# A change to a kernel

A Trainium2 kernel in raw Bass for eight cores. Each change is traced through the code before it is run; then its result is given, and at the end why.

## The inputs

From the reference program:

~~~python
D_MODEL = 1024
BATCH = 2
SEQ = 8192
DEPTH = 1
MIX_WIDTH = D_MODEL
ATTN_WIDTH = MIX_WIDTH // 2
SSM_WIDTH = MIX_WIDTH - ATTN_WIDTH
HEAD_DIM = 64
N_Q_HEADS = ATTN_WIDTH // HEAD_DIM
N_KV_HEADS = 2
KV_GROUP = N_Q_HEADS // N_KV_HEADS
WINDOW = 128
BLOCK = 128
ROPE_THETA = 500000.0
ROT_DIM = HEAD_DIM // 4
SSM_GROUP_CH = 16
N_SSM_GROUPS = SSM_WIDTH // SSM_GROUP_CH
SSM_STATE = 64
DT_MIN = 0.001
DT_MAX = 0.1
D_FF = 128 * ((8 * D_MODEL // 3 + 127) // 128)
CONV_WIDTH = 3
NORM_EPS = 1e-5
Q_COLS = N_Q_HEADS * HEAD_DIM
KV_COLS = N_KV_HEADS * HEAD_DIM
IN_COLS = Q_COLS + 2 * KV_COLS + SSM_WIDTH
MASK_VALUE = -1e30
def setup_inputs(seed: int = 0) -> dict:
    key = jax.random.key(seed)
    ks = jax.random.split(key, 28)
    f32 = jnp.float32
    nrm = lambda k, shape, s: jax.random.normal(k, shape, f32) * s
    gain = lambda k, shape: 1.0 + 0.01 * jax.random.normal(k, shape, f32)
    L_, G, P, C = DEPTH, N_SSM_GROUPS, SSM_STATE, SSM_GROUP_CH
    x = jax.random.normal(ks[0], (BATCH, SEQ, D_MODEL), f32)
    lam_im = math.pi * jnp.broadcast_to(jnp.arange(P, dtype=f32), (L_, G, P)) + 0.01 * jax.random.normal(ks[6], (L_, G, P), f32)
    log_step = jax.random.uniform(ks[7], (L_, G), f32, math.log(DT_MIN), math.log(DT_MAX))
    return {
        "x": x,
        "ln1_g": gain(ks[1], (L_, D_MODEL)),
        "w_in": nrm(ks[2], (L_, D_MODEL, IN_COLS), D_MODEL ** -0.5),
        "b_in": nrm(ks[3], (L_, IN_COLS), 0.02),
        "sinks": nrm(ks[4], (L_, N_Q_HEADS), 1.0),
        "lam_re": -0.5 + 0.01 * jax.random.normal(ks[5], (L_, G, P), f32),
        "lam_im": lam_im,
        "log_step": log_step,
        "ssm_b_re": nrm(ks[8], (L_, G, P, C), (2 * C) ** -0.5),
        "ssm_b_im": nrm(ks[9], (L_, G, P, C), (2 * C) ** -0.5),
        "ssm_c_re": nrm(ks[10], (L_, G, C, P), (2 * P) ** -0.5),
        "ssm_c_im": nrm(ks[11], (L_, G, C, P), (2 * P) ** -0.5),
        "ssm_d": nrm(ks[12], (L_, G, C), 1.0),
        "w_glu": nrm(ks[13], (L_, SSM_WIDTH, SSM_WIDTH), SSM_WIDTH ** -0.5),
        "b_glu": nrm(ks[14], (L_, SSM_WIDTH), 0.02),
        "g_attn": gain(ks[15], (L_, ATTN_WIDTH)),
        "g_ssm": gain(ks[16], (L_, SSM_WIDTH)),
        "w_out": nrm(ks[17], (L_, MIX_WIDTH, D_MODEL), MIX_WIDTH ** -0.5),
        "ln2_g": gain(ks[18], (L_, D_MODEL)),
        "w_up": nrm(ks[19], (L_, D_MODEL, 2 * D_FF), D_MODEL ** -0.5),
        "conv_w": nrm(ks[20], (L_, CONV_WIDTH, 2 * D_FF), CONV_WIDTH ** -0.5),
        "conv_b": nrm(ks[21], (L_, 2 * D_FF), 0.02),
        "w_down": nrm(ks[22], (L_, D_FF, D_MODEL), D_FF ** -0.5),
        "lnf_g": gain(ks[23], (D_MODEL,)),
    }
~~~

## The kernel

This version passes the check below. Parts that the changes do not touch are left out, as marked.

~~~python
import math
from contextlib import ExitStack
import numpy as np
import ml_dtypes
import concourse.bass as bass
import concourse.mybir as mybir
from concourse.bass_utils import run_bass_kernel_spmd
F32 = mybir.dt.float32
I32 = mybir.dt.int32
BF = mybir.dt.bfloat16
AF = mybir.ActivationFunctionType
ALU = mybir.AluOpType
AX = mybir.AxisListType
D = 1024
SEQ = 8192
QT = 2048
NH = 8
G = 32
DFF = 2816
NFC = DFF // 128
EPS = 1e-5
PI = math.pi
TWO_PI = 2.0 * math.pi
NTOK = QT + 128
NPT = 2560
class Counts:
    def __init__(self, known):
        self.n = {}
        self.value = {}
        self.known = known
    def up(self, name, event, by=1):
        self.n[name] = self.n.get(name, 0) + by
        self.value[name, event] = self.n[name]
        return by
    def of(self, name, event):
        return 1 if self.known is None else self.known.value[name, event]
    def last(self, name):
        return 1 if self.known is None else self.known.n[name]
SEMS = """consts memo w_in0 w_in1 w_in2 w_in3 w_in4 w_in5 w_vec w_pool x_in0 x_in1 x_in2 sq ln rstd hn hn_tp hnT u_acc u_out
z_tp z_act z_vec z_edge acc rope_in0 rope_in1 rope_a rope_b rope_add v_out v_tiles
ssm_in prep_v prep_a lb_b lb_a lb_x lb_tp lb pw_keep
score mx neg expo esk esk_exp den rden pT pt0 pt1 pv att att_sq att_ln att_rstd att_hn att_tp att_mix
# ... lines 43 to 48 left out
PH_A = ("w_vec w_pool sq ln rstd hn hn_tp hnT u_acc u_out z_tp z_act z_vec z_edge acc rope_a rope_b rope_add v_out v_tiles "
        "prep_v prep_a lb_b lb_a lb_x lb_tp lb pw_keep score mx neg expo esk esk_exp den rden pT pt0 pt1 pv att att_sq "
        "att_ln att_rstd att_hn att_tp att_mix").split()
PH_P = "cl_b cl_a cl ly2 kt kt_out t_zero t_put".split()
PH_C = ("arg ang sin absv cos decay coef bu_pre pre swap state st_copy bu rot_v rot_sum scan rot y_acc y_out gelu "
        "g_out y_in y_in0 y_in1 y_in2 y_in3 y_bf y_bf1 w_glu w_out").split()
PH_D = ("glu gate gated gsq gss gms gcol gstd grs mix_s proj res res_sq res_std "
        "res_rstd res_hn res_tp hn2T hs_out0 hs_out1 hs_out2 hs_out3").split()
PH_E = "wu up evac tap silu act_out wd".split()
NT = 64
NJ = 257
NA = 40
WIN = (4, 5, 6, 7, 3, 2, 1, 0)
def build_program(known):
    nc = bass.Bass("TRN2", target_bir_lowering=False)
    cnt = Counts(known)
    def din(name, shape, dt=F32):
        return nc.dram_tensor(name, list(shape), dt, kind="ExternalInput").ap()
# ... lines 67 to 100 left out
    out_d = nc.dram_tensor("out", [QT, D], F32, kind="ExternalOutput").ap()
    hs_d = nc.dram_tensor("hs", [QT, D], F32, kind="Internal").ap()
    gs_d = nc.dram_tensor("gs", [128, G, NJ], F32, kind="Internal").ap()
    es = ExitStack()
    psum = es.enter_context(nc.psum_tensor("psum", [128, 8, 512], F32))
# ... lines 106 to 108 left out
    sem = {s: es.enter_context(nc.semaphore(s)) for s in SEMS}
    def at(name, event):
        return sem[name], cnt.of(name, event)
    def end(name):
        return sem[name], cnt.last(name)
    def up(name, event, by=1):
        return sem[name], cnt.up(name, event, by)
    base = (nc.sbuf_base + 31) // 32 * 32
    top = [0]
    def f32(name, n):
        t = nc.alloc_sbuf_tensor_at(name, [128, n], F32, offset=base + 4 * top[0])
        top[0] += (n + 7) // 8 * 8
        return t[:]
    def bf(name, n):
        t = nc.alloc_sbuf_tensor_at(name, [128, n], BF, offset=base + 4 * top[0])
        top[0] += (n // 2 + 7) // 8 * 8
        return t[:]
# ... lines 126 to 144 left out
    CONSTS = [(ident_b, identb_d), (g1, g1_d), (flags, flags_d), (bub, bub_d), (ball, ball_d), (swapj, swapj_d), (maskt, mask_d), (sinkb, sink_d), (sgn, sgn_d), (dsk, dsk_d),
              (jcol, jcol_d), (bglu, bglu_d), (gmix, gmix_d), (cw, cw_d), (cb, cb_d)]
    R_Z = top[0]
# ... lines 148 to 152 left out
    R_Q = top[0]
    qTt = bf("qT", 4 * 17 * 128).rearrange("p (c t) -> p c t", c=4)
    R_K = top[0]
    kTt = bf("kT", 18 * 128)
    Vt = bf("V", 18 * 128).rearrange("p (j n) -> p j n", j=18)
    R_A = top[0]
# ... lines 159 to 164 left out
    R_T = top[0]
# ... lines 166 to 172 left out
    R_END = top[0]
# ... lines 174 to 177 left out
    def block(c, k):
        top[0] = R_Z + (c * 3 + k) * 1024
# ... lines 180 to 195 left out
    SSM_IN = [(pr["lre"], lre_d), (pr["lim"], lim_d), (pr["dt"], lstep_d)] + [
        (t.rearrange("p g c -> p (g c)"), d) for t, d in [(bs1, bs1_d), (bs2, bs2_d)]]
    top[0] = R_T
    LB = [bf(f"LB{i}", G * 128).rearrange("p (g n) -> p g n", g=G) for i in range(3)]
    btb = bf("btb", 512).rearrange("p (g c) -> p g c", g=G)
    R_W = top[0]
# ... lines 202 to 217 left out
    TT = bf("TT", G * 128).rearrange("p (g n) -> p g n", g=G)
# ... lines 219 to 223 left out
    CL = bf("CL", G * 144).rearrange("p (g n) -> p g n", g=G)
# ... lines 225 to 233 left out
    AB = f32("AB", 16)
# ... lines 235 to 244 left out
    R_H = top[0]
# ... lines 246 to 273 left out
    def by_token(t):
        return t.rearrange("p (t j) -> p j t", t=8)
# ... lines 276 to 298 left out
    UP = [(0, 410), (410, 410), (820, 410), (1230, 410), (1640, 408)]
    GC = [(0, 52), (52, 52), (104, 51), (155, 51), (206, 51)]
    def own_tile(n):
        return (0, 8) if n == 0 else (8 + 128 * (n - 1), 128)
    def bc16(t):
        return t.unsqueeze(2).to_broadcast([128, G, 16])
    WCH = [(ch, i % 6) for i, ch in enumerate((6, 7, 8, 9, 4, 14, 0, 10, 1, 11, 2, 12, 3, 13, 5))]
    def jobs(w):
        if w == 5:
            return [("r", 0, 4), ("v", 0, 5), ("r", 0, 0), ("r", 0, 1), ("t", 0, 0), ("r", 0, 2), ("r", 0, 3)]
        if w > 5:
            return [("r", 0, cj) for cj in range(5)] + [("v", 0, 5)] + [("r", 1, cj) for cj in range(4)] + [("v", 1, 5), ("r", 1, 4), ("t", 0, 0)]
        return []
    def rope_table(w, h):
        return (0, 256) if w == 5 else (256 + (w - 6) * 1024 + h * 512, 512)
    def rope_cols(w, h, cj):
        if cj == 5:
            lo, nb, nt = (4 * h, 128, 4) if w > 5 else (0, 32, 8)
            return lambda hn, dc: hn[:, dc, lo:lo + nt, 128 - nb:128], nb * nt, by_place(vT[:, 0:8 * nb])[:, lo:lo + nt, :], nt, nb
        if w == 5 and cj == 4:
            return lambda hn, dc: hn[:, dc, :, 96:128], 256, by_place(kTt[:, 0:256]), 8, 32
        if w == 5:
            return lambda hn, dc: hn[:, dc, :, 112:128], 128, by_place(qTt[:, cj, 0:128]), 8, 16
        n0 = (w - 6) * 8
        dst = qTt[:, cj, (1 + n0) * 128:(9 + n0) * 128] if cj < 4 else kTt[:, (2 + n0) * 128:(10 + n0) * 128]
        return lambda hn, dc: hn[:, dc, 4 * h:4 * h + 4, :], 512, by_place(dst)[:, 4 * h:4 * h + 4, :], 4, 128
    def by_place(t):
        return t.rearrange("p (b t) -> p t b", t=8)
    def v_tiles(w):
        return slice(0, 2) if w == 5 else slice(2 + (w - 6) * 8, 10 + (w - 6) * 8)
    def z_place(k):
        w, c = WIN[k // 4], k % 4
        if w < 6:
            return Zp[:, c, w // 2, :, w % 2 * 128:w % 2 * 128 + 128]
        return Zo[:, 8 * c:8 * c + 8, 1 + (w - 6) * 128:129 + (w - 6) * 128]
# ... lines 334 to 373 left out
    PLAN = list(order())
    assert PLAN.count(("early", 22)) == 1 and NT - NA >= 22
    def u_bank(t):
        return 6 + t % 2 if t < NA else 6
    acc_user = []
    tp_user = []
    for step, n in PLAN:
# ... lines 381 to 390 left out
        if step == "job":
            w, kind, h, cj = n
            acc_user += [("rope_a", (w, h, cj)), ("rope_b", (w, h, cj))] if kind == "r" else [("v_out" if kind == "v" else "v_tiles", (w, h))]
    acc_at = {u: k for k, u in enumerate(acc_user)}
    tp_at = {u: k for k, u in enumerate(tp_user)}
    rope_order = [k for s, k in acc_user if s == "rope_a"]
    last_acc = len(acc_user) - 1
    def h_buf(s):
        return s % 2 if s < 5 else 0
    def win_part(ch):
        c = ch - 6 if 6 <= ch < 10 else ch if ch < 6 else ch - 4
        return (winu if 6 <= ch < 10 else winq)[:, :, c * 128:(c + 1) * 128]
    def v4(t):
        return t.rearrange("p (g t c) -> p g t c", g=8, t=8)
    def lb_factors(n, second):
        gs = slice(n % 4 * 8, n % 4 * 8 + 8)
        return (pw[n // 4][second][:, gs, 7::-1].unsqueeze(3).to_broadcast([128, 8, 8, 16]),
                (bt, bt2)[second][:, gs, :].unsqueeze(2).to_broadcast([128, 8, 8, 16]))
    def cl_factors(c, second):
        gs = slice(c * 8, c * 8 + 8)
        return (pwk[second][:, gs, :].unsqueeze(3).to_broadcast([128, 8, 9, 16]),
                (cs1, cs2)[second][:, gs, :].unsqueeze(2).to_broadcast([128, 8, 9, 16]))
    def yq(g, n):
        return zq[:, g // 8, g % 8 * NJ:(g % 8 + n) * NJ].rearrange("p (g j) -> p g j", g=n)
    def angles(e, k):
        x, ki = C1[k % 2], S1[k % 2]
        e.wait_ge(*at("arg", (k, 7)))
        if k >= 2:
            e.wait_ge(*at("rot", (4 * k - 5, 1)))
        e.tensor_scalar(ki.bitcast(I32), x, 1.0 / TWO_PI, None, ALU.mult).then_inc(*up("ang", (k, 1)))
        e.wait_ge(*at("ang", (k, 1)))
        e.scalar_tensor_tensor(x, ki.bitcast(I32), -TWO_PI, x, ALU.mult, ALU.add).then_inc(*up("ang", (k, 2)))
        e.wait_ge(*at("ang", (k, 2)))
        e.tensor_scalar(x, x, PI, -PI, ALU.min, ALU.max).then_inc(*up("ang", (k, 3)))
    def pe(e):
        e.wait_ge(*end("consts"))
        def tp_bank(event):
            k = tp_at[event]
            if k >= 2:
                e.wait_ge(*at(*tp_user[k - 2]))
            return psb[4 + k % 2]
        def turn(t):
            e.wait_ge(*at("hn", t))
            o = tp_bank(("hnT", t))
            for c in range(8):
                ins = e.transpose(o[:, c * 128:(c + 1) * 128], hnb[t % 3][:, c * 128:(c + 1) * 128], ident_b)
            ins.then_inc(*up("hn_tp", t))
        def project_u(t):
            if t == 0:
                for ch in (6, 8):
                    e.wait_ge(*at("w_vec", ch))
                    e.wait_ge(*at("w_pool", ch + 1))
            e.wait_ge(*at("hnT", t))
            if t >= 2:
                e.wait_ge(*at("u_out", t - 2 if t <= NA else t - 1))
            h = hnT[h_buf(t // 8)]
            for dc in range(8):
                ins = e.matmul(ps[u_bank(t)], h[:, dc, t % 8, :], winu[:, dc, :], start=(dc == 0), stop=(dc == 7))
            ins.then_inc(*up("u_acc", t))
        def turn_u(k):
            s, c = divmod(k, 4)
            e.wait_ge(*at("u_out", 8 * s + 7))
            o = tp_bank(("z_act" if k % 2 == 0 else "z_vec", k))
            for j in range(8):
                ins = e.transpose(o[:, j * 128:(j + 1) * 128], ub[s % 2][:, c * 8 + j].rearrange("p t c -> p (t c)"), ident_b)
            ins.then_inc(*up("z_tp", k))
        def acc_bank(b):
            if b >= 4:
                e.wait_ge(*at(*acc_user[b - 4]))
            return ps[b % 4]
        def project(w, kind, h, n):
# ... lines 462 to 472 left out
            cols, num = rope_cols(w, h, n)[0:2]
            for s, ch in (("rope_a", n), ("rope_b", 6 + n)) if kind == "r" else (("v_out", 5),):
                b = acc_at[s, (w, h, n) if kind == "r" else (w, h)]
                o = acc_bank(b)
# ... lines 477 to 479 left out
        def scores(n):
            for k in range(4):
                if n == 0:
                    e.wait_ge(*at(*acc_user[last_acc - (last_acc - k) % 4]))
                else:
                    e.wait_ge(*at("expo", (n - 1, 2 * k + 1)))
                e.matmul(ps[k], ident_b, maskt[:, 0:512] if n == 1 else maskt[:, 512:1024], start=True, stop=False)
                for h in (2 * k, 2 * k + 1):
                    b0 = 64 * (h // 4)
                    ins = e.matmul(ps[k][:, (h % 2) * 256:(h % 2) * 256 + 256], qTt[b0:b0 + 64, h % 4, n * 128:(n + 1) * 128],
                                   kTt[b0:b0 + 64, n * 128:(n + 2) * 128], start=False, stop=(h % 2 == 1))
                ins.then_inc(*up("score", (n, k)))
        def turn_p(n):
            for half in range(2):
                e.wait_ge(*at("expo", (n, half * 4 + 3)))
                o = tp_bank(("pt0", n) if half == 0 else ("pt1", n))
                for i in range(8):
                    ins = e.transpose(o[:, i * 128:(i + 1) * 128], pbf[n % 2][:, half * 4 + i // 2, (i % 2) * 128:(i % 2 + 1) * 128], ident_b)
                ins.then_inc(*up("pT", (n, half)))
        def values(n):
            e.wait_ge(*at("pt0", n))
            e.wait_ge(*at("pt1", n))
            e.wait_ge(*at("att_sq", n - 1) if n > 0 else at("u_out", NA - 1))
            for h in range(8):
                for kk in range(2):
                    ins = e.matmul(ps[7][:, h * 64:(h + 1) * 64], ptb[:, h * 2 + kk, :],
                                   Vt[:, n + kk, (h // 4) * 64:(h // 4 + 1) * 64], start=(kk == 0), stop=(kk == 1))
            ins.then_inc(*up("pv", n))
        def turn_att(n):
            e.wait_ge(*at("att_hn", n))
            o = tp_bank(("att_mix", n))
            for c in range(4):
                ins = e.transpose(o[:, c * 128:(c + 1) * 128], attb[:, c * 128:(c + 1) * 128], ident_b)
            ins.then_inc(*up("att_tp", n))
# ... lines 514 to 538 left out
        def toeplitz(g4):
            e.wait_ge(*at("cl", g4 // 2))
            if g4 >= 4:
                e.wait_ge(*at("kt_out", g4 - 4))
            for j in range(4):
                g = g4 * 4 + j
                ins = e.matmul(ps[4 + g4 % 4][0:16, j * 128:(j + 1) * 128], btb[:, g, :], CL[:, g, 0:128], start=True, stop=True)
            ins.then_inc(*up("kt", g4))
        def inputs(q):
            if q >= 2 and q % 4 >= 2:
                e.wait_ge(*at("rot_v", (q - 2, 1)))
            for j in range(2):
                ins = e.matmul(ps[q % 2][:, j * 256:(j + 1) * 256], LB[0][:, 2 * q + j, :], Zo[:, 2 * q + j, 0:256], start=True, stop=True)
            ins.then_inc(*up("bu", (q, 0)))
            for j in range(2):
                for r in (0, 64):
                    ins = e.matmul(ps[2 + q % 2][r:r + 64, j * 256:(j + 1) * 256], LB[0][:, 2 * q + j, 64 - r:128 - r], Zo[:, 2 * q + j, 0:256], start=True, stop=True)
            ins.then_inc(*up("bu", (q, 1)))
# ... lines 557 to 569 left out
        def earlier_inputs(k):
            for b in range(4):
                if k > 0:
                    e.wait_ge(*at("rot_v", (4 * k - 2 + b % 2, b // 2)))
                for j in range(2):
                    g = 8 * k + 2 * b + j
                    for s in range(3):
                        num = 255 if s == 2 else 256
                        ins = e.matmul(ps[b][:, j * 256:j * 256 + num], LB[2 - s][:, g, :], Zp[:, k, s, 2 * b + j, 0:num],
                                       start=(s == 0), stop=(s == 2))
                ins.then_inc(*up("bu_pre", (k, b)))
# ... lines 581 to 596 left out
        def glu(k):
            c, m = divmod(k, 4)
            j0, nb = GC[c]
            if k >= 3:
                e.wait_ge(*at("gate", k - 3))
            for kc in range(4):
                ins = e.matmul(ps[(0, 1, 3)[k % 3]][:, 0:8 * nb], wglub[:, kc, m * 128:(m + 1) * 128],
                               ybq[kc][:, 8 * j0:8 * (j0 + nb)], start=(kc == 0), stop=(kc == 3))
            ins.then_inc(*up("glu", k))
        def square_sum(k):
            c, m = divmod(k, 4)
            e.wait_ge(*at("gsq", k))
            if m == 0 and c > 0:
                e.wait_ge(*at("gms", c - 1))
            e.matmul(ps[2][0:1, 0:8 * GC[c][1]], ones, sq2[k % 2][:, 0:8 * GC[c][1]], start=(m == 0), stop=(m == 3)).then_inc(*up("gss", k))
# ... lines 612 to 617 left out
        def oproj(n):
            t0, r = own_tile(n)
            for hf in range(2):
                if n > 0:
                    e.wait_ge(*at("res", (n - 1, hf)))
                for f in range(8):
                    m = qTt[:, f, t0 + 120:t0 + 120 + r] if f < 4 else mixS[:, f - 4, t0:t0 + r]
                    if n == 0 and f == 4 and hf == 0:
                        e.wait_ge(*end("mix_s"))
                    ins = e.matmul(ps[4 + 2 * hf + f // 4][0:r, :], m, woutb[:, f, hf * 512:(hf + 1) * 512], start=(f % 4 == 0), stop=(f % 4 == 3))
                ins.then_inc(*up("proj", (n, hf)))
        def turn_rows(n):
            r = own_tile(n)[1]
            e.wait_ge(*at("res_hn", n))
            if n >= 1:
                e.wait_ge(*at("hn2T", n - 1))
            for c in range(8):
                ins = e.transpose(psb[3][:, c * r:(c + 1) * r], hb2[n % 2][0:r, c * 128:(c + 1) * 128], ident_b[0:r, 0:r])
            ins.then_inc(*up("res_tp", n))
# ... lines 637 to 670 left out
        def square(t):
            s = t % 3
            e.wait_ge(*at(f"x_in{s}", t))
            if t >= 3:
                e.wait_ge(*at("hn_tp", t - 3))
            e.activation(hnb[s], xt[s], AF.Square, scale=1.0 / 32, accum_out=sst[s][:, 0:1]).then_inc(*up("sq", t))
            e.wait_ge(*at("sq", t))
            e.activation(sst[s][:, 1:2], sst[s][:, 0:1], AF.Ln, bias=epst).then_inc(*up("ln", t))
            e.wait_ge(*at("ln", t))
            e.activation(sst[s][:, 1:2], sst[s][:, 1:2], AF.Exp, scale=-0.5).then_inc(*up("rstd", t))
        def turned(t):
            s = t // 8
            k = tp_at["hnT", t]
            e.wait_ge(*at("hn_tp", t))
            if s >= 2:
                e.wait_ge(*at("u_acc", t - 8 if s >= 5 else t - 16))
                if t % 8 == 0 and s < 5 and jobs(WIN[s - 2]):
                    e.wait_ge(*at("acc", max(b for b, u in enumerate(acc_user) if u[1][0] == WIN[s - 2])))
            e.activation(hnT[h_buf(s)][:, :, t % 8, :], psb[4 + k % 2].rearrange("p (c t) -> p c t", c=8), AF.Copy).then_inc(*up("hnT", t))
        def expo(n, half):
            e.wait_ge(*at("neg", n))
            if n >= 2:
                e.wait_ge(*at("pT", (n - 2, half)))
            for h in range(4 * half, 4 * half + 4):
                e.activation(pbf[n % 2][:, h, :], ps[h // 2][:, h % 2 * 256:h % 2 * 256 + 256], AF.Exp, bias=negm[:, h:h + 1], scale=0.125,
                             accum_out=rsum[n % 2][:, h:h + 1]).then_inc(*up("expo", (n, h)))
# ... lines 697 to 762 left out
        def gate_weights(i):
            e.wait_ge(*at(f"wg_in{i % 3}", i))
            if i < 2:
                e.activation(wglub[:, 2 * i:2 * i + 2, :], wstD[i % 3].rearrange("p (c n) -> p c n", c=2), AF.Copy).then_inc(*up("w_glu", i))
            else:
                e.activation(woutb[:, i - 2, :], wstD[i % 3], AF.Copy, scale=gmix[:, i - 2:i - 1]).then_inc(*up("w_out", i))
# ... lines 769 to 789 left out
        def gate(k):
            c, m = divmod(k, 4)
            if k >= 3:
                e.wait_ge(*at("gsq", k - 3))
                e.wait_ge(*at("mix_s", k - 3))
            e.wait_ge(*at("glu", k))
            n = 8 * GC[c][1]
            e.activation(gs[k % 3][:, 0:n], ps[(0, 1, 3)[k % 3]][:, 0:n], AF.Sigmoid, bias=bglu[:, m:m + 1]).then_inc(*up("gate", k))
        def gate_square(k):
            n = 8 * GC[k // 4][1]
            e.wait_ge(*at("gated", k))
            if k >= 2:
                e.wait_ge(*at("gss", k - 2))
            e.activation(sq2[k % 2][:, 0:n], gs[k % 3][:, 0:n], AF.Square, scale=512.0 ** -0.5).then_inc(*up("gsq", k))
# ... lines 804 to 811 left out
        def root2(n):
            r = own_tile(n)[1]
            e.wait_ge(*at("res", (n, 1)))
            if n >= 2:
                e.wait_ge(*at("res_tp", n - 2))
            e.activation(hb2[n % 2][0:r], xr[n % 4][0:r], AF.Square, scale=1.0 / 32, accum_out=st2[n % 2][0:r, 0:1]).then_inc(*up("res_sq", n))
            e.wait_ge(*at("res_sq", n))
            e.activation(st2[n % 2][0:r, 1:2], st2[n % 2][0:r, 0:1], AF.Sqrt, bias=epst[0:r]).then_inc(*up("res_std", n))
        def turned_rows(n):
            e.wait_ge(*at("res_tp", n))
            if n == 0:
                e.activation(hn2T[:, :, 0:2], psb[3][:, 0:64].rearrange("p (c t) -> p c t", c=8)[:, :, 6:8], AF.Copy, scale=flag2).then_inc(*up("hn2T", n))
            else:
                e.activation(hn2T[:, :, (n - 1) * 128 + 2:n * 128 + 2], psb[3].rearrange("p (c t) -> p c t", c=8),
                             AF.Copy).then_inc(*up("hn2T", n))
# ... lines 827 to 833 left out
        def evac(k):
            fc, c = divmod(k, 5)
            n = UP[c][1]
            for gv, acc in enumerate((accg, accv)):
                ch = fc + gv * NFC
                e.wait_ge(*at("up", (k, gv)))
                if k >= 3:
                    e.wait_ge(*at("act_out", k - 3))
                e.activation(acc[k % 3][:, 0:n], ps[(2 * k + gv) % 8][:, 2:n + 2], AF.Identity, bias=cb[:, ch:ch + 1], scale=cw3[:, ch, 2:3]).then_inc(*up("evac", (k, gv)))
        def silu(k):
            a = accg[k % 3][:, 0:UP[k % 5][1]]
            e.wait_ge(*at("tap", (k, 0, 1)))
            e.activation(a, a, AF.Silu).then_inc(*up("silu", k))
# ... lines 847 to 861 left out
    def dve(e):
# ... lines 863 to 866 left out
        def weight(ch, s):
            e.wait_ge(*at(f"w_in{s}", ch))
            e.tensor_tensor(win_part(ch), wst[s].rearrange("p (c n) -> p c n", c=8),
                            g1.unsqueeze(2).to_broadcast([128, 8, 128]), ALU.mult).then_inc(*up("w_vec", ch))
        def norm(t):
            s = t % 3
            e.wait_ge(*at("rstd", t))
            e.tensor_scalar(hnb[s], xt[s], sst[s][:, 1:2], None, ALU.mult).then_inc(*up("hn", t))
        def u_out(t):
            s = t // 8
            e.wait_ge(*at("u_acc", t))
            if s >= 2 and t % 8 == 0:
                e.wait_ge(*at("z_tp", 4 * (s - 2) + 3))
            e.scalar_tensor_tensor(ub[s % 2][:, :, t % 8, :], bub.rearrange("p (g c) -> p g c", g=G), flags[:, WIN[s] // 2:WIN[s] // 2 + 1],
                                   ps[u_bank(t)].rearrange("p (g c) -> p g c", g=G), ALU.mult, ALU.add).then_inc(*up("u_out", t))
        def rope(w, h, cj):
            i = rope_order.index((w, h, cj))
            num = rope_cols(w, h, cj)[1]
            b = acc_at["rope_a", (w, h, cj)]
            c_, s_ = rct[:, 0:num], rst[:, 0:num]
            if w == 5 and cj < 4:
                c_, s_ = (t[:, 0:256].rearrange("p (t b) -> p t b", t=8)[:, :, 16:32] for t in (rct, rst))
            e.wait_ge(*at("rope_in0", (w, h)))
            e.wait_ge(*at("rope_in1", (w, h)))
            if i >= 2:
                e.wait_ge(*at("rope_add", rope_order[i - 2]))
            for s, ps_b, dst, bias, tab in (("rope_a", b, tA, ball[:, cj:cj + 1], c_), ("rope_b", b + 1, tB, ball[:, 5 + cj:6 + cj], s_)):
                e.wait_ge(*at("acc", ps_b))
                o, x = dst[i % 2][:, 0:num], ps[ps_b % 4][:, 0:num]
                if w == 5 and cj < 4:
                    o, x = (t.rearrange("p (t b) -> p t b", t=8) for t in (o, x))
                e.scalar_tensor_tensor(o, x, bias, tab, ALU.add, ALU.mult).then_inc(*up(s, (w, h, cj)))
        def value(w, kind, h):
            if kind == "v":
# ... lines 901 to 912 left out
        def maxima(n):
            for k in range(4):
                e.wait_ge(*at("score", (n, k)))
            e.reduce_max(mx, psum[:, 0:4, :].rearrange("p a (h k) -> p (a h) k", h=2), AX.X).then_inc(*up("mx", n))
            e.wait_ge(*at("mx", n))
            if n > 0:
                e.wait_ge(*at("expo", (n - 1, 7)))
            e.scalar_tensor_tensor(negm, mx, -0.125, nsink, ALU.mult, ALU.min).then_inc(*up("neg", n))
            e.wait_ge(*at("neg", n))
            if n >= 2:
                e.wait_ge(*at("den", n - 2))
            e.tensor_tensor(esk[n % 2], sinkb, negm, ALU.add).then_inc(*up("esk", n))
        def denominators(n):
            e.wait_ge(*at("esk_exp", n))
            e.tensor_tensor(rden[n % 2], rsum[n % 2], esk[n % 2], ALU.add).then_inc(*up("den", n))
            e.wait_ge(*at("den", n))
            e.reciprocal(rden[n % 2], rden[n % 2]).then_inc(*up("rden", n))
        def heads(n):
            e.wait_ge(*at("pv", n))
            e.wait_ge(*at("rden", n))
            if n > 0:
                e.wait_ge(*at("att_hn", n - 1))
            e.tensor_tensor(att.rearrange("p (h d) -> p h d", h=8), ps[7].rearrange("p (h d) -> p h d", h=8),
                            rden[n % 2].unsqueeze(2).to_broadcast([128, 8, 64]), ALU.mult).then_inc(*up("att", n))
            e.wait_ge(*at("att", n))
            e.scalar_tensor_tensor(ps[7], att, 1.0 / 512, att, ALU.mult, ALU.mult, accum_out=ass).then_inc(*up("att_sq", n))
        p = pr
        def step(ins, event=None):
            key = event if event is not None else ("step", cnt.n.get("prep_v", 0))
            ins.then_inc(*up("prep_v", key))
            e.wait_ge(*at("prep_v", key))
        def wrap(x, ki):
            step(e.tensor_scalar(ki.bitcast(I32), x, 1.0 / TWO_PI, None, ALU.mult))
            step(e.scalar_tensor_tensor(x, ki.bitcast(I32), -TWO_PI, x, ALU.mult, ALU.add))
            step(e.tensor_scalar(x, x, PI, -PI, ALU.min, ALU.max))
        def b9(t):
            return t.unsqueeze(2).to_broadcast([128, G, 9])
# ... lines 950 to 1024 left out
        def weight_quarter(n):
            if n == 0:
                e.tensor_copy(btb, bt).then_inc(*up("prep_v", "btb"))
            if n > 0:
                e.wait_ge(*at("lb_x", n - 1))
            e.tensor_tensor(v4(X1), *lb_factors(n, 0), ALU.mult).then_inc(*up("lb_a", n))
# ... lines 1031 to 1092 left out
        def earlier(k):
# ... lines 1094 to 1099 left out
            for gi in range(8):
                e.wait_ge(*at("bu_pre", (k, gi // 2)))
                F = ps[gi // 2][:, gi % 2 * 256:gi % 2 * 256 + 256]
# ... lines 1103 to 1111 left out
        def rotate(q):
            k, j = divmod(q, 4)
            i = k % 2
            e.wait_ge(*at("bu", (q, 0)))
            e.tensor_tensor(tm1[q % 2], ps[q % 2].rearrange("p (g j) -> p g j", g=2), C1[i][:, 2 * j:2 * j + 2, 2:258], ALU.mult).then_inc(*up("rot_v", (q, 0)))
            e.wait_ge(*at("bu", (q, 1)))
            if q > 0:
                e.wait_ge(*at("rot_sum", q - 1))
            e.tensor_tensor(tm2, ps[2 + q % 2].rearrange("p (g j) -> p g j", g=2), S1[i][:, 2 * j:2 * j + 2, 2:258], ALU.mult).then_inc(*up("rot_v", (q, 1)))
            e.wait_ge(*at("rot_v", (q, 1)))
            e.tensor_tensor(tm1[q % 2], tm1[q % 2], tm2, ALU.add).then_inc(*up("rot_sum", q))
# ... lines 1123 to 1127 left out
            e.tensor_copy(wv[:, :, 0:1], st[:, 2 * j:2 * j + 2].unsqueeze(2)).then_inc(*up("st_copy", q))
            e.wait_ge(*at("rot_sum", q))
            for n in range(2):
                g = 2 * q + n
                e.tensor_tensor_scan(wv[:, n, 1:NJ], rho8[:, g:g + 1].to_broadcast([128, 256]), tm1[q % 2][:, n, :], st[:, 2 * j + n:2 * j + n + 1],
                                     ALU.mult, ALU.add).then_inc(*up("scan", (q, n)))
            e.wait_ge(*at("st_copy", q))
            e.wait_ge(*at("scan", (q, 1)))
            if q >= 2:
                e.wait_ge(*at("y_acc", (q - 2, 1)))
            e.tensor_tensor(P1[q % 2], wv, C1[i][:, 2 * j:2 * j + 2, 1:258], ALU.mult).then_inc(*up("rot", (q, 0)))
            e.tensor_tensor(P2[q % 2], wv, S1[i][:, 2 * j:2 * j + 2, 1:258], ALU.mult).then_inc(*up("rot", (q, 1)))
        def y_out(q):
            for j in range(2):
                g = 2 * q + j
                e.wait_ge(*at("y_acc", (q, j)))
                e.scalar_tensor_tensor(yq(g, 1)[:, 0], Zo[:, g, 0:NJ], dsk[:, g:g + 1], ps[4 + (q % 2) * 2 + j][:, 0:NJ],
                                       ALU.mult, ALU.add).then_inc(*up("y_out", (q, j)))
        for k in range(4):
            earlier(k)
            if 0 < k < 3:
                angles(e, k + 1)
            for q in range(4 * k, 4 * k + 4):
                rotate(q)
                if q % 4 >= 1:
                    scan(q - 1)
                if q == 2:
                    angles(e, 1)
                if q % 4 >= 2:
                    y_out(q - 2)
            scan(4 * k + 3)
            y_out(4 * k + 2)
            y_out(4 * k + 3)
        by_tokens(e, 3, 96, 128)
        for s in PH_C:
            e.wait_ge(*end(s))
        e.memset(ones, 1.0).then_inc(*up("gated", "ones"))
        def gated(k):
            c, m = divmod(k, 4)
            j0, nb = GC[c]
            e.wait_ge(*at("gate", k))
            g = gs[k % 3][:, 0:8 * nb].rearrange("p (j t) -> p j t", t=8)
            y = by_token(yrow[m])[:, j0:j0 + nb, :]
            e.tensor_tensor(g, g, y, ALU.mult).then_inc(*up("gated", k))
        def sums(c):
            j0, nb = GC[c]
            e.wait_ge(*at("gss", 4 * c + 3))
            e.tensor_copy(srow[0:1, 8 * j0:8 * (j0 + nb)], ps[2][0:1, 0:8 * nb]).then_inc(*up("gms", c))
        for k in range(20):
            gated(k)
            if k % 4 == 1 and k > 4:
                sums(k // 4 - 1)
        sums(4)
        e.wait_ge(*at("gstd", 1))
        e.reciprocal(scol[0:8, 0:1], scol[0:8, 0:1]).then_inc(*up("grs", 0))
        e.reciprocal(scol[:, 1:17], scol[:, 1:17]).then_inc(*up("grs", 1))
        def resid(n):
            s = n % 4
            r = own_tile(n)[1]
            e.wait_ge(*at(f"xr_in{s}", n))
            if n == 0:
                e.wait_ge(*at("grs", 1))
            for hf in range(2):
                h = xr[s][0:r, hf * 512:(hf + 1) * 512]
                e.wait_ge(*at("proj", (n, hf)))
                e.scalar_tensor_tensor(h, ps[5 + 2 * hf][0:r, :], scol[0:r, n:n + 1], h, ALU.mult, ALU.add).then_inc(*up("res", (n, hf, "ssm")))
                e.wait_ge(*at("res", (n, hf, "ssm")))
                e.tensor_tensor(h, ps[4 + 2 * hf][0:r, :], h, ALU.add).then_inc(*up("res", (n, hf)))
        def norm2(n):
            s = n % 2
            r = own_tile(n)[1]
            e.wait_ge(*at("res_std", n))
            e.reciprocal(st2[s][0:r, 1:2], st2[s][0:r, 1:2]).then_inc(*up("res_rstd", n))
            e.wait_ge(*at("res_rstd", n))
            e.scalar_tensor_tensor(hb2[s][0:r], xr[n % 4][0:r], st2[s][0:r, 1:2], g2[0:r], ALU.mult, ALU.mult).then_inc(*up("res_hn", n))
        e.wait_ge(*at("g2_in", "all"))
        for n in range(18):
            if n < 17:
                resid(n)
            if n >= 1:
                norm2(n - 1)
        for s in PH_D:
            e.wait_ge(*end(s))
        def taps(k, gv):
            fc, c = divmod(k, 5)
            n = UP[c][1]
            ch = fc + gv * NFC
            a = (accg, accv)[gv][k % 3][:, 0:n]
            e.wait_ge(*at("evac", (k, gv)))
            for i in range(2):
                e.scalar_tensor_tensor(a, ps[(2 * k + gv) % 8][:, 1 - i:n + 1 - i], cw3[:, ch, 1 - i:2 - i], a, ALU.mult, ALU.add).then_inc(*up("tap", (k, gv, i)))
                e.wait_ge(*at("tap", (k, gv, i)))
        for k in range(5 * NFC):
            for gv in range(2):
                taps(k, gv)
        for s in PH_E:
            e.wait_ge(*end(s))
        e.wait_ge(*end("lnf_in"))
        for n in range(16):
            s = n % 2
            e.wait_ge(*at(f"hr_in{s}", n))
            if n >= 2:
                e.wait_ge(*at(f"out_w{s}", n - 2))
            for hf in range(2):
                cols = slice(hf * 512, (hf + 1) * 512)
                e.wait_ge(*at("down", (n, hf)))
                e.tensor_tensor(ob[s][:, cols], ps[s * 2 + hf], hr[s][:, cols], ALU.add).then_inc(*up("fin", (n, hf)))
            e.wait_ge(*at("fin_std", n))
            e.reciprocal(st3[s][:, 1:2], st3[s][:, 1:2]).then_inc(*up("fin_rstd", n))
            e.wait_ge(*at("fin_rstd", n))
            e.scalar_tensor_tensor(ob[s], ob[s], st3[s][:, 1:2], lnf, ALU.mult, ALU.mult).then_inc(*up("fin_out", n))
    def pool(e):
        e.wait_ge(*end("consts"))
        for ch, s in WCH:
            if ch in (6, 8):
                continue
            e.wait_ge(*at(f"w_in{s}", ch))
            e.tensor_tensor(win_part(ch), wst[s].rearrange("p (c n) -> p c n", c=8),
                            g1.unsqueeze(2).to_broadcast([128, 8, 128]), ALU.mult).then_inc(*up("w_pool", ch))
        for step, n in PLAN:
            if step == "job" and n[1] == "r":
                w, kind, h, cj = n
                num, dst, nt, nb = rope_cols(w, h, cj)[1:]
                r = rope_order.index((w, h, cj))
                e.wait_ge(*at("rope_b", (w, h, cj)))
                a, b = (t[r % 2][:, 0:num].rearrange("p (t b) -> p t b", t=nt) for t in (tA, tB))
                e.tensor_tensor(dst, a, b, ALU.add).then_inc(*up("rope_add", (w, h, cj)))
            if step == "weight":
                e.wait_ge(*at("prep_v", ("pw", 2)))
                if n > 0:
                    e.wait_ge(*at("lb_x", n - 1))
                e.tensor_tensor(v4(X2), *lb_factors(n, 1), ALU.mult).then_inc(*up("lb_b", n))
                e.wait_ge(*at("lb_b", n))
                e.wait_ge(*at("lb_a", n))
                if n >= 2:
                    e.wait_ge(*at("lb_tp", n - 2))
                e.tensor_tensor(xb[n % 2], X1.rearrange("p (g n) -> p g n", g=8), X2.rearrange("p (g n) -> p g n", g=8), ALU.subtract).then_inc(*up("lb_x", n))
            if step == "keep":
                e.wait_ge(*at("lb_x", 11))
                for i in range(2):
                    e.tensor_copy(pwk[i], pw[0][i]).then_inc(*up("pw_keep", i))
        for s in PH_A:
            e.wait_ge(*end(s))
        e.memset(TT, 0.0).then_inc(*up("t_zero", "all"))
        for s in PH_C:
            e.wait_ge(*end(s))
        for k in range(20):
            c, m = divmod(k, 4)
            j0, nb = GC[c]
            e.wait_ge(*at("gated", k))
            e.tensor_copy(mixS[:, m, 8 * j0:8 * (j0 + nb)], gs[k % 3][:, 0:8 * nb]).then_inc(*up("mix_s", k))
        for s in PH_D:
            e.wait_ge(*end(s))
        def weight_up(fc):
            e.wait_ge(*at("wu_in", fc))
            if fc >= 2:
                e.wait_ge(*at("up", (5 * fc - 6, 1)))
            e.tensor_copy(wub[fc % 2], wus).then_inc(*up("wu", fc))
        def weight_down(f):
            e.wait_ge(*at("wd_in", f))
            e.tensor_copy(wdb[:, f, :], wds).then_inc(*up("wd", f))
        weight_up(0)
        weight_up(1)
        for k in range(5 * NFC):
            fc, c = divmod(k, 5)
            t0, n = UP[c]
            if c == 0 and 0 < fc < NFC - 1:
                weight_up(fc + 1)
            if c == 2:
                weight_down(fc)
            e.wait_ge(*at("silu", k))
            e.wait_ge(*at("tap", (k, 1, 1)))
            e.tensor_tensor(actT[:, fc, t0:t0 + n], accg[k % 3][:, 0:n], accv[k % 3][:, 0:n], ALU.mult).then_inc(*up("act_out", k))
    def by_tokens(e, k, p0, p1):
        if k < 3:
            e.wait_ge(*at("y_in", k))
        else:
            for p in range(p0, p1, 32):
                e.wait_ge(*at(f"y_in{p // 32}", 12 + p // 32))
        src, dst = by_token(yrow[k][p0:p1]), ybq[k][p0:p1].rearrange("p (j t) -> p j t", t=8)
        if p0 == 0:
            e.activation(dst, src, AF.Copy).then_inc(*up("y_bf", (k, p0)))
        else:
            e.tensor_copy(dst, src).then_inc(*up("y_bf1", (k, p0)))
    def sp(e):
        for dst, src in CONSTS[0:4]:
            e.dma_start(out=dst, in_=src).then_inc(*up("consts", "all", 16))
        def xload(t):
            s = t % 3
            if t >= 3:
                e.wait_ge(*at("hn", t - 3))
            e.dma_start(out=xt[s], in_=xw[8 * WIN[t // 8] + t % 8]).then_inc(*up(f"x_in{s}", t, 16))
        def wload(i):
            ch, s = WCH[i]
            if i >= 6:
                c0 = WCH[i - 6][0]
                e.wait_ge(*at("w_vec" if c0 in (6, 8) else "w_pool", c0))
            e.dma_start(out=wst[s], in_=win[ch]).then_inc(*up(f"w_in{s}", ch, 16))
        for i in range(4):
            wload(i)
        for t in range(3):
            xload(t)
        for dst, src in CONSTS[4:]:
            e.dma_start(out=dst, in_=src).then_inc(*up("consts", "all", 16))
        for t in range(3, NT):
            if 5 <= t < 16:
                wload(t - 1)
            if t == 9:
                for dst, src in SSM_IN:
                    e.dma_start(out=dst, in_=src).then_inc(*up("ssm_in", "all", 16))
            if t in TABLES:
                table_load(e, *TABLES[t])
            xload(t)
        for s in PH_A:
            e.wait_ge(*end(s))
        for dst, src in ((cs1, cs1_d), (cs2, cs2_d)):
            e.dma_start(out=dst.rearrange("p g c -> p (g c)"), in_=src).then_inc(*up("cl_in", "all", 16))
        e.wait_ge(*at("cl", 3))
        for r in (0, 64):
            e.dma_start(out=LY2[r:r + 64], in_=CL[64 - r:128 - r, :, 16:144]).then_inc(*up("ly2", "all", 16))
        e.wait_ge(*end("kt_out"))
        e.wait_ge(*end("t_zero"))
        for s in range(8):
            e.dma_start(out=TT[s * 16:(s + 1) * 16, :, s * 16:128], in_=Kt[0:16, :, 0:128 - s * 16]).then_inc(*up("t_put", "all", 16))
        def gate_weights(i):
            if i >= 3:
                e.wait_ge(*at("w_glu" if i < 5 else "w_out", i - 3))
            src = wglu_v[:, 2 * i:2 * i + 2, :] if i < 2 else wout_v[:, i - 2, :]
            e.dma_start(out=wstD[i % 3].rearrange("p (c n) -> p c n", c=2) if i < 2 else wstD[i % 3], in_=src).then_inc(*up(f"wg_in{i % 3}", i, 16))
        gs_v = gs_d.rearrange("(t c) g n -> c g t n", t=8)
        for k in range(3):
            e.wait_ge(*at("gelu", 4 * k + 3))
            e.dma_start(out=gs_d[:, 8 * k:8 * k + 8, :], in_=yq(8 * k, 8)).then_inc(*up("g_out", k, 16))
            e.wait_ge(*at("g_out", k))
            for g in range(8):
                e.dma_start(out=yrow[k][16 * g:16 * g + 16].rearrange("p (t n) -> p t n", t=8), in_=gs_v[:, 8 * k + g]).then_inc(*up("y_in", k, 16))
        e.wait_ge(*at("rot", (11, 1)))
        for i in range(3):
            gate_weights(i)
        for q in range(12, 16):
            e.wait_ge(*at("gelu", q))
            e.dma_start(out=gs_d[:, 2 * q:2 * q + 2, :], in_=yq(2 * q, 2)).then_inc(*up("g_out", q, 16))
            e.wait_ge(*at("g_out", q))
            for g in (2 * q, 2 * q + 1):
                e.dma_start(out=z3[16 * (g - 24):16 * (g - 24) + 16].rearrange("p (t n) -> p t n", t=8), in_=gs_v[:, g]).then_inc(*up(f"y_in{q - 12}", q, 16))
            for i in range(3 * (q - 11), min(10, 3 * (q - 11) + 3)):
                gate_weights(i)
        e.wait_ge(*at("w_out", 8))
        e.dma_start(out=g2, in_=g2_d).then_inc(*up("g2_in", "all", 16))
        for s in PH_C:
            e.wait_ge(*end(s))
        def rload(n):
            if n >= 4:
                e.wait_ge(*at(f"hs_out{n % 4}", n - 4) if n > 4 else at("res_hn", 0))
                if n > 4:
                    e.wait_ge(*at("res_hn", n - 4))
            if n == 0:
                e.dma_start(out=xr[0][0:8], in_=xh_d).then_inc(*up("xr_in0", n, 16))
            else:
                e.dma_start(out=xr[n % 4], in_=xo_d[(n - 1) * 128:n * 128, :]).then_inc(*up(f"xr_in{n % 4}", n, 16))
        for n in range(4):
            rload(n)
        for n in range(17):
            if n > 0:
                e.wait_ge(*at("res", (n, 1)))
                e.dma_start(out=hs_d[(n - 1) * 128:n * 128, :], in_=xr[n % 4]).then_inc(*up(f"hs_out{n % 4}", n, 16))
            if 4 <= n + 3 < 17:
                rload(n + 3)
        for s in PH_D:
            e.wait_ge(*end(s))
        for fc in range(NFC):
            if fc:
                e.wait_ge(*at("wu", fc - 1))
            e.dma_start(out=wus.rearrange("p c n -> p (c n)"), in_=wup_d[fc]).then_inc(*up("wu_in", fc, 16))
            if fc:
                e.wait_ge(*at("wd", fc - 1))
            e.dma_start(out=wds, in_=wd_v[:, fc, :]).then_inc(*up("wd_in", fc, 16))
        for s in PH_E:
            e.wait_ge(*end(s))
        e.dma_start(out=lnf, in_=lnf_d).then_inc(*up("lnf_in", "all", 16))
        for n in range(16):
            if n >= 2:
                e.wait_ge(*at("fin", (n - 2, 1)))
            e.dma_start(out=hr[n % 2], in_=hs_d[n * 128:(n + 1) * 128, :]).then_inc(*up(f"hr_in{n % 2}", n, 16))
            if n >= 1:
                e.wait_ge(*at("fin_out", n - 1))
                e.dma_start(out=out_d[(n - 1) * 128:n * 128, :], in_=ob[(n - 1) % 2]).then_inc(*up(f"out_w{(n - 1) % 2}", n - 1, 16))
        e.wait_ge(*at("fin_out", 15))
        e.dma_start(out=out_d[15 * 128:16 * 128, :], in_=ob[1]).then_inc(*up("out_w1", 15, 16))
        e.wait_ge(*end("out_w0"))
        e.wait_ge(*end("out_w1"))
    TABLES = {12: (5, 0), 25: (6, 0), 29: (6, 1), 33: (7, 0), 37: (7, 1)}
    def table_load(e, w, h):
        c0, num = rope_table(w, h)
        if w > 5:
            before = {(6, 0): (5, 0, 3), (6, 1): (6, 0, 4), (7, 0): (6, 1, 4), (7, 1): (7, 0, 4)}[w, h]
            e.wait_ge(*at("rope_b", before))
        e.dma_start(out=rct[:, 0:num], in_=ropec_d[:, c0:c0 + num]).then_inc(*up("rope_in0", (w, h), 16))
        e.dma_start(out=rst[:, 0:num], in_=ropes_d[:, c0:c0 + num]).then_inc(*up("rope_in1", (w, h), 16))
    with nc.Block() as block:
        block.tensor(pe)
        block.scalar(act)
        block.vector(dve)
        block.gpsimd(pool)
        block.sync(sp)
    es.close()
    return nc, cnt
def build_nc():
    return build_program(build_program(None)[1])[0]
def _host_inputs(inp):
    f32 = np.float32
    x = np.asarray(inp["x"], f32)
    w_in = np.asarray(inp["w_in"], f32)[0]
    b_in = np.asarray(inp["b_in"], f32)[0]
    def pcol(v):
        return np.ascontiguousarray(np.asarray(v, f32).reshape(-1, 128).T)
    cols = []
    zero_col = -1
    for j in range(4):
        cols += list(range(j * 64, j * 64 + 64)) + list(range((4 + j) * 64, (4 + j) * 64 + 64))
    cols += list(range(512, 640)) + list(range(640, 768)) + list(range(768, 1280))
    def partner(base):
        c = [zero_col] * 64
        for i in range(8):
            c[i] = base + 8 + i
            c[8 + i] = base + i
        return c
    for j in range(4):
        cols += partner(j * 64) + partner((4 + j) * 64)
    cols += partner(512) + partner(576)
    cols = np.array(cols)
    w_ext = np.concatenate([w_in, np.zeros((D, 1), f32)], axis=1)
    b_ext = np.concatenate([b_in, np.zeros((1,), f32)])
    win = np.ascontiguousarray(w_ext[:, cols].reshape(8, 128, 15, 128).transpose(2, 1, 0, 3).reshape(15, 128, 1024))
    ball = pcol(b_ext[cols])
    shared = dict(
        win=win, ball=np.ascontiguousarray(np.concatenate([ball[:, 0:5], ball[:, 10:15], ball[:, 5:6]], 1)),
        bub=np.ascontiguousarray(np.broadcast_to(b_in[768:1280][None, :], (128, 512))).astype(f32), g1=pcol(inp["ln1_g"][0]),
        identb=np.eye(128, dtype=f32).astype(ml_dtypes.bfloat16),
        swapj=np.roll(np.eye(128, dtype=f32), 64, axis=1),
    )
    sinks = np.asarray(inp["sinks"], f32)[0]
    shared["sinkb"] = np.ascontiguousarray(np.broadcast_to(sinks[None, :], (128, 8))).astype(f32)
    lre = np.asarray(inp["lam_re"], f32)[0].T
    lim = np.asarray(inp["lam_im"], f32)[0].T
    shared["lre"] = np.ascontiguousarray(np.concatenate([lre, lre], 0))
    shared["lim"] = np.ascontiguousarray(np.concatenate([lim, lim], 0))
    shared["lstep"] = np.ascontiguousarray(np.broadcast_to(np.asarray(inp["log_step"], f32)[0][None, :], (128, G))).astype(f32)
    shared["sgn"] = np.concatenate([-np.ones((64, 1), f32), np.ones((64, 1), f32)], 0)
    bre = np.asarray(inp["ssm_b_re"], f32)[0].transpose(1, 0, 2).reshape(64, G * 16)
    bim = np.asarray(inp["ssm_b_im"], f32)[0].transpose(1, 0, 2).reshape(64, G * 16)
    shared["bs1"] = np.ascontiguousarray(np.concatenate([bre, bim], 0))
    shared["bs2"] = np.ascontiguousarray(np.concatenate([bim, bre], 0))
    cre = np.asarray(inp["ssm_c_re"], f32)[0].transpose(2, 0, 1).reshape(64, G * 16)
    cim = np.asarray(inp["ssm_c_im"], f32)[0].transpose(2, 0, 1).reshape(64, G * 16)
    shared["cs1"] = np.ascontiguousarray(np.concatenate([cre, cim], 0))
    shared["cs2"] = np.ascontiguousarray(np.concatenate([cim, cre], 0))
    dsk = np.asarray(inp["ssm_d"], f32)[0].T
    shared["dsk"] = np.ascontiguousarray(np.tile(dsk, (8, 1)))
    shared["jcol"] = np.ascontiguousarray(np.broadcast_to(np.arange(-1, 257, dtype=f32)[None, :], (128, 258)))
    shared["wglu"] = np.ascontiguousarray(np.asarray(inp["w_glu"], f32)[0])
    shared["bglu"] = pcol(inp["b_glu"][0])
    shared["wout"] = np.ascontiguousarray(np.asarray(inp["w_out"], f32)[0])
    shared["gmix"] = pcol(np.concatenate([np.asarray(inp["g_attn"], f32)[0], np.asarray(inp["g_ssm"], f32)[0]]))
    shared["g2"] = np.ascontiguousarray(np.broadcast_to(np.asarray(inp["ln2_g"], f32)[0][None, :], (128, D))).astype(f32)
    wu = np.asarray(inp["w_up"], f32)[0].reshape(8, 128, 2, NFC, 128)
    shared["wup"] = np.ascontiguousarray(wu.transpose(3, 1, 0, 2, 4).reshape(NFC, 128, 2048))
    cwv = np.asarray(inp["conv_w"], f32)[0]
    shared["cw"] = np.ascontiguousarray(cwv.T.reshape(44, 128, 3).transpose(1, 0, 2).reshape(128, 132))
    shared["cb"] = pcol(inp["conv_b"][0])
    shared["wdown"] = np.ascontiguousarray(np.asarray(inp["w_down"], f32)[0])
    shared["lnf"] = np.ascontiguousarray(np.broadcast_to(np.asarray(inp["lnf_g"], f32)[None, :], (128, D))).astype(f32)
    qi = np.arange(128)[:, None]
    kj = np.arange(256)[None, :]
    diff = qi + 128 - kj
    band = (diff >= 0) & (diff < 128)
    m_gen = np.where(band, 0.0, -1e30).astype(f32)
    m_first = np.where(band & (kj >= 128), 0.0, -1e30).astype(f32)
    inv_freq = (500000.0 ** (-np.arange(8, dtype=np.float64) * 2.0 / 16.0))
    def by_place(n):
        return (np.arange(n // 8)[None, :] * 8 + np.arange(8)[:, None]).reshape(-1)
    rows = np.concatenate([-256 + by_place(256), by_place(1024), 1024 + by_place(1024)])
    maps = []
    for c in range(8):
        b, q = divmod(c, 4)
        xwv = np.zeros((8, 1024, D), f32)
        fl = np.zeros((128, 4), f32)
        for k in range(4):
            qq = q - 3 + k
            if qq >= 0:
                xwv[2 * k:2 * k + 2] = x[b, qq * QT:(qq + 1) * QT].reshape(2, 1024, D)
                fl[:, k] = 1.0
        xwv = np.ascontiguousarray(xwv.reshape(8, 128, 8, D).transpose(0, 2, 1, 3).reshape(64, 128, D))
        xh = np.zeros((8, D), f32)
        if q > 0:
            xh[:] = x[b, q * QT - 8:q * QT]
        pos = (q * QT + rows).astype(np.float64)
        ang = (pos[None, :].astype(np.float32) * inv_freq[:, None].astype(np.float32)).astype(np.float64)
        cs, sn = np.cos(ang).astype(f32), np.sin(ang).astype(f32)
        rc = np.ones((128, 2304), f32)
        rs = np.zeros((128, 2304), f32)
        for b0 in (0, 64):
            rc[b0:b0 + 8] = cs
            rc[b0 + 8:b0 + 16] = cs
            rs[b0:b0 + 8] = -sn
            rs[b0 + 8:b0 + 16] = sn
        m = dict(shared)
        m.update(xw=xwv, xo=np.ascontiguousarray(x[b, q * QT:(q + 1) * QT]), xh=xh, flags=fl, ropec=rc, ropes=rs,
                 mask=np.ascontiguousarray(np.concatenate([m_first if q == 0 else m_gen] * 2 + [m_gen] * 2, 1)).astype(ml_dtypes.bfloat16))
        maps.append(m)
    return maps
_NC_CACHE = {}
def kernel(**inputs):
    maps = _host_inputs(inputs)
    if "nc" not in _NC_CACHE:
        _NC_CACHE["nc"] = build_nc()
    nc = _NC_CACHE["nc"]
    res = run_bass_kernel_spmd(nc, maps, core_ids=list(range(8)))
    out = np.zeros((2, SEQ, D), np.float32)
    for c in range(8):
        b, q = divmod(c, 4)
        out[b, q * QT:(q + 1) * QT] = np.asarray(res.results[c]["out"], np.float32)
    return out
~~~

## The check

Each version is built for the chip and then run in the instruction-level simulator with its race detector on. The run must end, and the outputs must be finite and agree with the reference within bounds. A version can fail by a data race, a semaphore race, a deadlock, NaN or inf, wrong values, a read of memory that it has not written, or a refusal by the build. The simulator fills memory that was never written with NaN and refuses most reads of bytes that still belong to an earlier tile. The race detector takes semaphore waits and drains, with what follows from them, as order. Queue order serves between TensorE's matmuls and transposes, except in the row-tile case below; on another engine it does not order a compute instruction's write after an earlier compute instruction's read, whatever the distance. It also counts as data races, when nothing orders them, two engines on one PSUM bank and 32-partition quadrant, reads included; two matmuls from different row tiles of one tiling mode into one bank and quadrant; and two Pool instructions in which different Q7 cores both read or both write the same 16 partitions, the cores being counted from each operand's start partition. A wait on an engine's compute instruction covers its earlier compute instructions. Most reads of SBUF or PSUM bytes last written under another tensor's name are refused, padding included.

## Change 1, to the kernel above

~~~diff
--- before.py
+++ after.py
@@ -1252,6 +1252,8 @@
                 e.wait_ge(*at("rope_b", (w, h, cj)))
                 a, b = (t[r % 2][:, 0:num].rearrange("p (t b) -> p t b", t=nt) for t in (tA, tB))
                 e.tensor_tensor(dst, a, b, ALU.add).then_inc(*up("rope_add", (w, h, cj)))
+                if (w, h, cj) in NEXT:
+                    table_load(e, *NEXT[w, h, cj])
             if step == "weight":
                 e.wait_ge(*at("prep_v", ("pw", 2)))
                 if n > 0:
@@ -1335,8 +1337,8 @@
             if t == 9:
                 for dst, src in SSM_IN:
                     e.dma_start(out=dst, in_=src).then_inc(*up("ssm_in", "all", 16))
-            if t in TABLES:
-                table_load(e, *TABLES[t])
+            if t == 12:
+                table_load(e, 5, 0)
             xload(t)
         for s in PH_A:
             e.wait_ge(*end(s))
@@ -1416,12 +1418,9 @@
         e.dma_start(out=out_d[15 * 128:16 * 128, :], in_=ob[1]).then_inc(*up("out_w1", 15, 16))
         e.wait_ge(*end("out_w0"))
         e.wait_ge(*end("out_w1"))
-    TABLES = {12: (5, 0), 25: (6, 0), 29: (6, 1), 33: (7, 0), 37: (7, 1)}
+    NEXT = {(5, 0, 3): (6, 0), (6, 0, 4): (6, 1), (6, 1, 4): (7, 0), (7, 0, 4): (7, 1)}
     def table_load(e, w, h):
         c0, num = rope_table(w, h)
-        if w > 5:
-            before = {(6, 0): (5, 0, 3), (6, 1): (6, 0, 4), (7, 0): (6, 1, 4), (7, 1): (7, 0, 4)}[w, h]
-            e.wait_ge(*at("rope_b", before))
         e.dma_start(out=rct[:, 0:num], in_=ropec_d[:, c0:c0 + num]).then_inc(*up("rope_in0", (w, h), 16))
         e.dma_start(out=rst[:, 0:num], in_=ropes_d[:, c0:c0 + num]).then_inc(*up("rope_in1", (w, h), 16))
     with nc.Block() as block:
~~~

### Trace

1. The diff, hunk by hunk.
 - Hunk 1, in `pool`: after each `rope_add`, `if (w, h, cj) in NEXT: table_load(e, *NEXT[w, h, cj])`. This puts DMAs into `rct` and `rst` on the Pool queue, counted on `rope_in0` and `rope_in1`.
 - Hunk 2, in `sp`: the `TABLES` lookup becomes `if t == 12: table_load(e, 5, 0)`, so only the first load stays there.
 - Hunk 3: `TABLES` becomes `NEXT` with four entries, and the `rope_b` wait inside `table_load` goes. No buffer, bank or shape is added.

2. Is each `NEXT` key the last reader of its table half? `jobs(5)` gives the rope jobs in the order cj 4, 0, 1, 2, 3, so (5,0,3) is last. For w = 6, half 0 runs cj 0..4 and half 1 runs 0..3, then `("v", 1, 5)`, then 4. So (6,0,4), (6,1,4) and (7,0,4) end their halves. The keys and values match the old `before` map pair for pair.

3. Does the lost `rope_b` wait leave the overwrite of `rct` unordered? The Pool code does `e.wait_ge(*at("rope_b", (w, h, cj)))` before its add, with the same event the removed line used. The DMA is issued later in the same stream, so after that wait. On VectorE `rope_a` is issued before `rope_b`, and the check lets a wait on an instruction cover earlier ones. Both table reads are therefore finished; the old order survives in another place.

4. Is the DMA legal from Pool? It reads DRAM and writes SBUF, and touches no PSUM. The Trainium skill (DMA: Bandwidth & Descriptors) lists plain DMAs issued from GpSimd as software-generated. `NEXT` is assigned before `nc.Block()` runs the engine functions, and `table_load` is likewise defined. The (5,0) load fills columns 0:256, the others 0:512, the same as before.

5. Which numbers do the waits now carry? `Counts.up` does `self.n[name] = self.n.get(name, 0) + by` and then `self.value[name, event] = self.n[name]`. The value of an event is thus the running total in the order in which the Python code is traced, across all engines. The functions are registered as `block.tensor(pe)`, `block.scalar(act)`, `block.vector(dve)`, `block.gpsimd(pool)`, `block.sync(sp)`: `pool` comes before `sp`.

6. Running that by hand for `rope_in0`, each load adding 16. In the passing kernel all five `up` calls were in `sp`: (5,0)=16, (6,0)=32, (6,1)=48, (7,0)=64, (7,1)=80. After the change `pool` is traced first, giving (6,0)=16, (6,1)=32, (7,0)=48, (7,1)=64. Then `sp` at t = 12 gives (5,0)=80. `rope_in1` gets the same five numbers. The second build reads these from `known`, so every `at("rope_in0", ...)` uses them.

7. What happens at the first rope job, (5,0,4)? VectorE executes `e.wait_ge(*at("rope_in0", (w, h)))` with (5,0), that is `rope_in0 >= 80`. At run time `sp` issues the (5,0) load, which raises the semaphore by 16 only. The remaining 64 must come from the four Pool loads. The first is issued after Pool passes `wait rope_b (5,0,3)`.

8. Can Pool reach it otherwise? Its first rope step is (5,0,4), which waits for `rope_b (5,0,4)`. That increment is on the VectorE instruction behind the wait for 80. So VectorE waits for Pool loads, and Pool waits for VectorE. The semaphore stays at 16. No other printed line raises `rope_in0`. `order` and parts of `dve` are left out, but `rope` itself is printed, and no step order breaks a cycle within the first job.

9. Could another fault show earlier? The only altered traffic before that point is the unchanged (5,0) load in `sp`. Its increment of 16 cannot satisfy any wait on the rope semaphores by mistake: the wait for (6,0) at 16 sits behind the blocked job on VectorE. `sp` goes on loading x until its own waits stall.

10. Forecast: the data ordering of the moved loads closes by step 3, but the bookkeeping of `rope_in0` and `rope_in1` does not survive two issuing functions traced in the opposite order to execution. The stall at `rope_in0 >= 80` is certain on every schedule, and the cycle between VectorE and Pool is met before any moved DMA is issued. The expected failure is a deadlock.

Verdict before the run: it deadlocks (chance of passing: 3 in 100).

### Result

The version deadlocked.

~~~text
DeadlockException: Deadlock detected!
simulate(): machine quiescent with 5 timeline(s) still parked — deadlock:
  Core 0: DVE waits for PL, PL waits for DVE.
  Core 0: DVE is stuck at I-9988 (EventSemaphore, just before kernel.py:898): rope_in0 (Sem126) is 16 and must be >= 80. PL I-13269 (DMACopy, kernel.py:1424) would add 16, but comes 10 instructions after I-13259, where PL is stuck; 3 more instructions would add to it.
  Core 0: PL is stuck at I-13259 (EventSemaphore, just before kernel.py:1254): rope_b (Sem129) is 0 and must be >= 1. DVE I-9993 (TensorScalarPtr, kernel.py:898) would add 1, but comes 5 instructions after I-9988, where DVE is stuck; 24 more instructions would add to it.
  Core 0: PE is stuck at I-678 (EventSemaphore, just before kernel.py:436): hn (Sem116) is 19 and must be >= 20. DVE I-10001 (TensorScalarPtr, kernel.py:874) would add 1, but comes 13 instructions after I-9988, where DVE is stuck; 44 more instructions would add to it.
  Core 0: ACT is stuck at I-7564 (EventSemaphore, just before kernel.py:689): hn_tp (Sem117) is 19 and must be >= 20. PE I-687 (Matmult, kernel.py:436) would add 1, but comes 9 instructions after I-678, where PE is stuck; 44 more instructions would add to it.
  Core 0: SP is stuck at I-14068 (EventSemaphore, just before kernel.py:1321): hn (Sem116) is 19 and must be >= 20. DVE I-10001 (TensorScalarPtr, kernel.py:874) would add 1, but comes 13 instructions after I-9988, where DVE is stuck; 44 more instructions would add to it.
~~~

## Trying a fix

Steps 5 to 8 found this: `rope_in0` is 16 where DVE needs 80, and PL waits for `rope_b`. A repair must count (5,0) first on both semaphores. Loading it from `pool` before `PLAN` does so and keeps one issuing queue per semaphore.

~~~diff
--- before.py
+++ after.py
@@ -1245,4 +1245,5 @@
             e.tensor_tensor(win_part(ch), wst[s].rearrange("p (c n) -> p c n", c=8),
                             g1.unsqueeze(2).to_broadcast([128, 8, 128]), ALU.mult).then_inc(*up("w_pool", ch))
+        table_load(e, 5, 0)
         for step, n in PLAN:
             if step == "job" and n[1] == "r":
@@ -1338,6 +1339,4 @@
                 for dst, src in SSM_IN:
                     e.dma_start(out=dst, in_=src).then_inc(*up("ssm_in", "all", 16))
-            if t == 12:
-                table_load(e, 5, 0)
             xload(t)
         for s in PH_A:
~~~

All five loads are traced and issued in one stream, so both semaphores give 16, 32, 48, 64 and 80 in use order. Pool issues (5,0) after its wait for chunk 5, which `sp` loads at t = 15, hence later than the old t = 12. The weight loop needs no rope result. The remaining risk is a left-out VectorE order that needs the table before that chunk; the stall at `hn` 19 makes it unlikely. Chance of passing: 93 in 100.

The patched version passed the check.

The pass confirms that the five loads, counted in one stream, satisfy their waits, with no race reported; the patched version was not run on a chip. It cures the fault and keeps the change. It gives up the SP load at t = 12: (5, 0) now waits behind Pool's weight loop. "A repair must count (5,0) first" is too strong: a semaphore pair of its own for (5, 0) would also mend the thresholds. This was not run.

## Why change 1 failed

The rule that decides the case is in `Counts.up`: an event's wait value is the running total in trace order, so it is right only where the increments traced up to the event are also those made up to it at run time. Before the change every increment of the two table semaphores was traced in `sp`, in issue order, and the registration order of the engines could not matter. A chip would hang too: the thresholds are built into the waits.

The trace in hindsight. The forecast of a deadlock was right. Steps 5 to 8 decided it, and the message confirms both the recount and the VectorE–Pool cycle.

Step 9 holds, but only for the reason it gives: SP's (5, 0) increment alone reaches the (6, 0) threshold, and the earlier block keeps that wait from being reached.

Step 8's "no step order breaks a cycle within the first job" was argued with `order` left out; the result settles it. Step 3's ordering of the moved loads could not be tested by the stalled run; the patched version keeps those lines and passed.

To carry over. When a DMA is moved to another engine's function and wait values are running totals taken in trace order, recount each event's total over all functions that increment the semaphore, and compare that order with the order in which the increments happen at run time.
